# A change to a kernel

A Trainium2 kernel in Tile for eight cores. Each change is traced through the code before it is run; then its result is given, and at the end why.

## The inputs

From the reference program:

~~~python
D_MODEL = 1024
BATCH = 1
SEQ = 512
DEPTH = 1
GLA_HEADS = 4
GLA_DK_HEAD = 64
GLA_DV_HEAD = 128
GLA_DK = GLA_HEADS * GLA_DK_HEAD
GLA_DV = GLA_HEADS * GLA_DV_HEAD
GLA_GATE_RANK = 16
GLA_GATE_TAU = 16.0
GLA_CHUNK = 64
SWA_Q_HEADS = 8
SWA_KV_HEADS = 2
SWA_HEAD_DIM = 64
SWA_WINDOW = 128
SWA_BLOCK = 128
SWA_Q_DIM = SWA_Q_HEADS * SWA_HEAD_DIM
SWA_KV_DIM = SWA_KV_HEADS * SWA_HEAD_DIM
POOL_GROUPS = 4
POOL_GROUP_DIM = 128
POOL_DIM = POOL_GROUPS * POOL_GROUP_DIM
POOL_WINDOWS = (2, 4, 8, 16)
N_BRANCHES = 3
D_FF = 2816
CONV_WIDTH = 3
RMS_EPS = 1e-6
SPLIT_SIZES = (GLA_DK, GLA_DK, GLA_DV, GLA_GATE_RANK, GLA_DV,
               SWA_Q_DIM, SWA_KV_DIM, SWA_KV_DIM,
               POOL_DIM,
               N_BRANCHES * D_MODEL)
N_IN = sum(SPLIT_SIZES)
SPLIT_POINTS = tuple(int(v) for v in np.cumsum(SPLIT_SIZES)[:-1])
kernel_name = "hybrid_gla_swa_pool_gated_convffn"
_drawn_inputs = setup_float32
def setup_float32(seed: int = 0) -> dict:
    key = jax.random.key(0)
    ks = jax.random.split(key, 20)
    L = DEPTH
    def nrm(k, shape, scale):
        return jax.random.normal(k, shape, jnp.float32) * scale
    return {
        "x": nrm(ks[0], (BATCH, SEQ, D_MODEL), 1.0),
        "norm_mix_pre": 1.0 + nrm(ks[1], (L, D_MODEL), 0.05),
        "norm_mix_post": 1.0 + nrm(ks[2], (L, D_MODEL), 0.05),
        "norm_ffn_pre": 1.0 + nrm(ks[3], (L, D_MODEL), 0.05),
        "norm_ffn_post": 1.0 + nrm(ks[4], (L, D_MODEL), 0.05),
        "w_in": nrm(ks[5], (L, D_MODEL, N_IN), D_MODEL ** -0.5),
        "gla_w_gate_up": nrm(ks[6], (L, GLA_GATE_RANK, GLA_DK), GLA_GATE_RANK ** -0.5),
        "gla_b_gate": nrm(ks[7], (L, GLA_DK), 0.1),
        "gla_norm": 1.0 + nrm(ks[8], (L, GLA_DV), 0.05),
        "swa_sinks": nrm(ks[9], (L, SWA_Q_HEADS), 0.5),
        "pool_w": nrm(ks[10], (L, POOL_GROUPS, POOL_GROUP_DIM, POOL_GROUP_DIM), POOL_GROUP_DIM ** -0.5),
        "pool_scale": 1.0 + nrm(ks[11], (L, POOL_DIM), 0.05),
        "w_branch_gla": nrm(ks[12], (L, GLA_DV, D_MODEL), GLA_DV ** -0.5),
        "w_branch_swa": nrm(ks[13], (L, SWA_Q_DIM, D_MODEL), SWA_Q_DIM ** -0.5),
        "w_branch_pool": nrm(ks[14], (L, POOL_DIM, D_MODEL), POOL_DIM ** -0.5),
        "w_out": nrm(ks[15], (L, D_MODEL, D_MODEL), D_MODEL ** -0.5),
        "ffn_w_up": nrm(ks[16], (L, D_MODEL, 2 * D_FF), D_MODEL ** -0.5),
        "ffn_conv_w": nrm(ks[17], (L, CONV_WIDTH, 2 * D_FF), CONV_WIDTH ** -0.5),
        "ffn_conv_b": nrm(ks[18], (L, 2 * D_FF), 0.01),
        "ffn_w_down": nrm(ks[19], (L, D_FF, D_MODEL), D_FF ** -0.5),
    }
def setup_float32(seed=0):
    import zlib
    import numpy as np
    out = dict(_drawn_inputs(seed))
    spreads = {}
    factors = {'gla_b_gate': 2.819, 'swa_sinks': 6.667, 'ffn_conv_b': 6.866}
    for name, (base, spread) in spreads.items():
        noise = np.random.default_rng([zlib.crc32(name.encode()), seed]).standard_normal(out[name].shape)
        drawn = base * np.exp(spread * noise) if base else spread * noise
        out[name] = __import__('jax').numpy.asarray(drawn.astype(out[name].dtype))
    for name, factor in factors.items():
        out[name] = (out[name] * factor).astype(out[name].dtype)
    return out
def setup_inputs():
    return {k: jnp.asarray(v).astype(jnp.bfloat16) for k, v in setup_float32(0).items()}
~~~

## The kernel

This version passes the check below.

~~~python
from contextlib import ExitStack
import numpy as np
import ml_dtypes
import concourse.bass as bass
from concourse import mybir
from concourse.libnrt import CoreAddress, get_dma_mask_from_physical, logical_to_physical_core_id
BF = mybir.dt.bfloat16
F32 = mybir.dt.float32
ACT = mybir.ActivationFunctionType
ALU = mybir.AluOpType
AX = mybir.AxisListType
NPBF = ml_dtypes.bfloat16
G8 = [list(range(8))]
EPS = 1e-6
CLAMP = float(np.exp(40.0))
NEG = -1e30
def input_shard_spec():
    h = ("core_b", "hbm")
    return {
        "gla_w_gate_up": (None, None, h),
        "gla_b_gate": (None, h),
        "gla_norm": (None, h),
        "swa_sinks": (None, h),
        "pool_w": (None, h, None, None),
        "pool_scale": (None, h),
        "ffn_w_down": (None, ("core_a", "core_b", "hbm"), None),
    }
def early_table():
    i = np.arange(128)
    tri = (i[:, None] <= i[None, :]) / 16.0
    bmask = (i[:, None] // 32 == np.arange(4)[None, :]) * 1.0
    return np.concatenate([tri, bmask], 1).astype(NPBF)
def late_table():
    i = np.arange(128)
    comb = (i[:, None] // 4 == i[None, :] // 4) / 1024.0
    sel = np.zeros((128, 196))
    sel[i, 67 + 4 * (i % 16)] = 1.0
    return np.concatenate([comb, sel], 1).astype(NPBF)
def core_table():
    tabs = []
    i = np.arange(128)
    for pid in range(8):
        a, g = pid // 4, pid % 4
        w = (2, 4, 8, 16)[g]
        tp, t = i[:, None], i[None, :]
        mats = []
        for blk in range(2):
            tg = t + 128 * (2 * a + blk)
            cnt = np.minimum(tg + 1, w)
            D = ((tp <= t) & (t - tp < w)) / cnt - (tp == t)
            P = ((t + 128 - tp) < w) / cnt * (0.0 if (2 * a + blk) == 0 else 1.0)
            mats += [P, D]
        tabs.append(np.concatenate(mats, 1))
    return np.concatenate(tabs, 0).astype(NPBF)
def flag_table():
    return np.repeat(np.where(np.arange(8) >= 4, 0.0, -1e30), 128).reshape(1024, 1).astype(np.float32)
def kernel(tc, ins, outs):
    nc = tc.nc
    V, S, T, P, SY = nc.vector, nc.scalar, nc.tensor, nc.gpsimd, nc.sync
    x, out = ins["x"][0], outs[0][0]
    wiv = ins["w_in"][0].rearrange("(k p) n -> p k n", p=128)
    id_d = nc.inline_tensor(np.eye(128).astype(NPBF), "id_d")
    cst_d = nc.inline_tensor(early_table(), "cst_d")
    late_d = nc.inline_tensor(late_table(), "late_d")
    core_d = nc.inline_tensor(core_table(), "core_d")
    flag_d = nc.inline_tensor(flag_table(), "flag_d")
    with tc.sbuf_pool(name="sb", bufs=1) as sb, tc.psum_pool(name="pp", bufs=8) as pp, tc.manual_schedule(), ExitStack() as stack:
        def st(name, shape, dt=BF):
            return sb.tile(shape, dt, name=name)
        def ps(shape, dt=F32):
            sz = 512 if dt == F32 else 1024
            t = pp.tile([128, sz], dt, name="bank")
            n = int(np.prod(shape[1:]))
            v = t[:shape[0], 0:n]
            if len(shape) == 3:
                v = v.rearrange("p (a b) -> p a b", a=shape[1])
            elif len(shape) == 4:
                v = v.rearrange("p (a b c) -> p a b c", a=shape[1], b=shape[2])
            return v
        dst = [st(f"dst{i}", [128, 8, 32]) for i in range(3)]
        gts = [st(f"gts{i}", [128, 8, 64]) for i in range(3)]
        hg = [[st(f"hg{i}{j}", [128, 8, 2, 32]) for j in range(4)] if i == 0 else [st("hg1", [128, 8, 8, 32])] for i in range(2)]
        frec = [st(f"frec{i}", [128, 1024]) for i in range(4)]
        wbp, wbg, wbs = wb = [st(nm, [128, 4, 1024]) for nm in ("w_branch_pool", "w_branch_gla", "w_branch_swa")]
        yall = [wbp[:, 2 * a:2 * a + 2, :].rearrange("p k (r c) -> p (k r) c", c=256) for a in range(2)]
        shared = [t[:] for t in (*dst, *gts, *hg[0], *hg[1], *frec, wbp)]
        cc = stack.enter_context(tc.collective(replica_groups=G8, shared_outs=shared, sems=19))
        sems = iter(cc.sems)
        def exchange(o, i, acq, **kw):
            r = next(sems)
            n = cc.remote_dma_broadcast_einops(o, i, remote_sem=r, **kw)
            cc.wait_inc(r, n, acquire=[acq])
            return cc.last_trigger
        ident_t = st("ident_t", [128, 128])
        S.dma_start(out=ident_t[:], in_=id_d[:, :])
        ident = ident_t[:]
        S.preload_act_table_set("natural_log_exp_and_others")
        prm = st("prm", [26, 128])
        xt = [st(f"x{n}", [128, 1024]) for n in range(4)]
        for n in range(4):
            SY.dma_start(out=xt[n][:], in_=x[128 * n:128 * n + 128, :])
            if n == 0:
                SY.dma_start(out=prm[0:8, :], in_=ins["norm_mix_pre"][0].rearrange("(k p) -> k p", p=128))
        warm = st("warm", [128, 512])
        V.memset(warm[:], 0.0)
        epsc = st("epsc", [128, 1], F32)
        V.memset(epsc[:], EPS)
        onec = st("onec", [128, 1], F32)
        V.memset(onec[:], 1.0)
        lnq = st("lnq", [128, 1], F32)
        V.memset(lnq[:], float(np.log(0.125)))
        ln2 = st("ln2", [128, 1], F32)
        V.memset(ln2[:], float(np.log(2.0)))
        lnh = st("lnh", [128, 1], F32)
        V.memset(lnh[:], float(np.log(0.5)))
        on16 = st("on16", [128, 128])
        V.memset(on16[:], 1.0 / 16)
        onesd = st("onesd", [128, 128])
        V.memset(onesd[:], 1.0 / 1024)
        lowb = st("lowb", [128, 4, 32])
        V.memset(lowb[:], 0.0)
        V.memset(lowb[:, :, 16:17], 1.0)
        ek = st("ek", [128, 4, 128], F32)
        V.memset(ek[:], 0.0)
        qTz = st("qTz", [128, 2, 2, 128])
        V.memset(qTz[:], 0.0)
        qz = st("qz", [128, 2, 2, 128])
        V.memset(qz[:], 0.0)
        kh = st("kh", [128, 3, 2, 64])
        V.memset(kh[:, 2, 0, :], 0.0)
        us = st("us", [128, 2, 3, 514])
        V.memset(us[:, :, :, 0:2], 0.0)
        wr = st("wr", [128, 64])
        P.memset(wr[:], 0.0)
        pid = nc.partition_id()
        pa = pid // 4
        ph = pid % 4
        kv = (pid // 2) % 2
        flag = st("flag", [128, 1], F32)
        msk = st("msk", [128, 2, 2, 128])
        sink = st("sink", [128, 2], F32)
        nsink = st("nsink", [128, 2], F32)
        wg = st("wg", [128, 8, 400])
        SY.dma_start(out=wg[:, :, 192:208], in_=wiv[:, :, 1024:1040])
        SY.dma_start(out=wg[:, :, 0:64], in_=wiv[:, :, bass.ds(ph * 64 + 256, 64)])
        SY.dma_start(out=wg[:, :, 64:192], in_=wiv[:, :, bass.ds(ph * 128 + 512, 128)])
        cst = st("cst", [128, 132])
        SY.dma_start(out=cst[:], in_=cst_d[:, :])
        tri, bmask = cst[:, 0:128], cst[:, 128:132]
        SY.dma_start(out=wg[:, :, 208:272], in_=wiv[:, :, bass.ds(ph * 64, 64)])
        SY.dma_start(out=wg[:, :, 272:400], in_=wiv[:, :, bass.ds(ph * 128 + 1040, 128)])
        SY.dma_start(out=flag[:], in_=flag_d[bass.ds(pid * 128, 128), :])
        for b in range(4):
            P.dma_start(out=wr[32 * b:32 * b + 16, :], in_=ins["gla_w_gate_up"][0])
        for b in range(4):
            P.dma_start(out=wr[32 * b + 16:32 * b + 17, :], in_=ins["gla_b_gate"][:, :])
        P.dma_start(out=sink[:], in_=ins["swa_sinks"][0].partition_broadcast(128))
        w2 = st("w2", [128, 8, 384])
        SY.dma_start(out=w2[:, :, 128:192], in_=wiv[:, :, bass.ds(kv * 64 + 2064, 64)])
        SY.dma_start(out=w2[:, :, 192:256], in_=wiv[:, :, bass.ds(kv * 64 + 2192, 64)])
        SY.dma_start(out=w2[:, :, 256:384], in_=wiv[:, :, bass.ds(ph * 128 + 2320, 128)])
        SY.dma_start(out=w2[:, :, 0:128], in_=wiv[:, :, bass.ds(ph * 128 + 1552, 128)])
        wgate = st("wgate", [128, 8, 384])
        for i in range(2):
            SY.dma_start(out=wgate[:, 4 * i:4 * i + 4], in_=wiv[:, 4 * i:4 * i + 4, bass.ds(pid * 384 + 2832, 384)])
        ctab = st("ctab", [128, 512])
        SY.dma_start(out=ctab[:], in_=core_d[bass.ds(pid * 128, 128), :])
        poolw = st("poolw", [128, 128])
        SY.dma_start(out=poolw[:], in_=ins["pool_w"][0, 0])
        xo = st("xo", [64, 1024])
        for a in range(2):
            SY.dma_start(out=xo[32 * a:32 * a + 32, :], in_=x[bass.ds(pid * 32 + 256 * a, 32), :])
        thr = []
        def after(load, first):
            tc.add_manual_dep(load.ins, first.ins.name, mybir.DependencyInfo(mybir.DependencyClass.Sync, mybir.DependencyReason.DATA), reason="queue depth")
        def load(o, i):
            thr.append(SY.dma_start(out=o, in_=i))
            n = 4 if len(thr) <= 12 else 3
            if len(thr) > n:
                after(thr[-1], thr[-1 - n])
        cwr = st("cwr", [8, 352])
        tiny = [dict(out=prm[8 + 8 * i:16 + 8 * i, :], in_=ins[nm][0].rearrange("(k p) -> k p", p=128)) for i, nm in enumerate(("norm_mix_post", "norm_ffn_pre"))]
        tiny += [dict(out=prm[24 + i:25 + i, :], in_=ins[nm][:, :]) for i, nm in enumerate(("gla_norm", "pool_scale"))]
        for i, v in enumerate([ins["ffn_conv_w"][0, j] for j in range(3)] + [ins["ffn_conv_b"][0]]):
            tiny.append(dict(out=cwr[2 * i:2 * i + 2, :], in_=v.rearrange("(h c) -> h c", h=2)[:, bass.ds(pid * 352, 352)]))
        for nm, t in zip(("w_branch_pool", "w_branch_gla", "w_branch_swa"), wb):
            for k in range(4):
                load(t[:, k, :], ins[nm][0, 128 * k:128 * k + 128, :])
                if tiny:
                    SY.dma_start(**tiny.pop(0))
        wo = st("wo", [128, 8, 1024])
        for k in range(8):
            load(wo[:, k, :], ins["w_out"][0, 128 * k:128 * k + 128, :])
        def heat(n):
            o = ps([128, 512])
            for _ in range(n):
                T.matmul(o, warm[:, 0:128], warm[:], start=True, stop=True)
        heat(6)
        pt = ps([128, 8], BF)
        T.transpose(pt, prm[0:8, :], ident[0:8, 0:8])
        g_pre = st("g_pre", [128, 8], F32)
        V.tensor_copy(g_pre[:], pt)
        hT = st("hT", [128, 8, 512])
        ss0 = st("ss0", [128, 4], F32)
        rs0 = st("rs0", [128, 4], F32)
        junk = st("junk", [128, 1024])
        def xtr(n):
            p = ps([128, 8, 128], BF)
            for k in range(8):
                T.transpose(p[:, k, :], xt[n][:, 128 * k:128 * k + 128], ident)
            return p
        def evac(n, p):
            V.tensor_tensor(out=hT[:, :, 128 * n:128 * n + 128], in0=p, in1=g_pre[:].unsqueeze(2).to_broadcast([128, 8, 128]), op=ALU.mult)
        def rstd(lo, hi):
            S.activation(rs0[:, lo:hi], ss0[:, lo:hi], ACT.Ln, bias=epsc[:], scale=1.0 / 1024)
            S.activation(rs0[:, lo:hi], rs0[:, lo:hi], ACT.Exp, scale=-0.5)
        for n in range(3):
            p = xtr(n)
            if n < 2:
                heat(2)
            evac(n, p)
        pa3, pb3 = ps([128, 4, 128], BF), ps([128, 4, 128], BF)
        for k in range(8):
            T.transpose((pa3, pb3)[k // 4][:, k % 4, :], xt[3][:, 128 * k:128 * k + 128], ident)
        V.tensor_tensor(out=hT[:, 0:4, 384:512], in0=pa3, in1=g_pre[:, 0:4].unsqueeze(2).to_broadcast([128, 4, 128]), op=ALU.mult)
        for n in range(2):
            S.activation(junk[:], xt[n][:], ACT.Square, accum_out=ss0[:, n:n + 1])
        rstd(0, 2)
        for k in range(4):
            S.activation(hT[:, 4 + k, 384:512], pb3[:, k, :], ACT.Copy, scale=g_pre[:, 4 + k:5 + k])
        for n in range(2, 4):
            S.activation(junk[:], xt[n][:], ACT.Square, accum_out=ss0[:, n:n + 1])
        rstd(2, 4)
        hO = st("hO", [128, 8, 256])
        for i in range(2):
            V.tensor_copy(hO[:, :, 128 * i:128 * i + 128], hT[:, :, bass.ds(pa * 256 + 128 * i, 128)])
        bd = st("bd", [128, 4, 64])
        P.tensor_tensor(out=bd[:], in0=wr[:].unsqueeze(1).to_broadcast([128, 4, 64]), in1=bmask.unsqueeze(2).to_broadcast([128, 4, 64]), op=ALU.mult)
        rs0b = st("rs0b", [128, 4])
        P.tensor_copy(rs0b[:], rs0[:])
        P.tensor_scalar(out=nsink[:], in0=sink[:], scalar1=-1.0, scalar2=None, op0=ALU.mult)
        later = st("later", [128, 128])
        P.tensor_scalar(out=later[:], in0=tri, scalar1=16.0, scalar2=None, op0=ALU.mult)
        P.tensor_tensor(out=later[:], in0=later[:], in1=ident, op=ALU.subtract)
        P.tensor_scalar(out=msk[:, 0, 1], in0=later[:], scalar1=NEG, scalar2=None, op0=ALU.mult)
        P.tensor_scalar(out=msk[:, 1, 1], in0=later[:], scalar1=NEG, scalar2=None, op0=ALU.mult)
        P.tensor_scalar(out=msk[:, 1, 0], in0=later[:], scalar1=-NEG, scalar2=NEG, op0=ALU.mult, op1=ALU.add)
        P.tensor_scalar(out=msk[:, 0, 0], in0=msk[:, 1, 0], scalar1=flag[:], scalar2=None, op0=ALU.add)
        tris = st("tris", [128, 128])
        V.tensor_tensor(out=tris[:], in0=on16[:], in1=tri, op=ALU.subtract)
        lhs = [lambda k: hT[:, k, 0:128], lambda k: hT[:, k, 128:256], lambda k: hO[:, k, 0:128], lambda k: hO[:, k, 128:256]]
        def proj(b, w, lo, hi):
            o = ps([128, hi - lo])
            for k in range(8):
                T.matmul(o, lhs[b](k), w[:, k, lo:hi], start=k == 0, stop=k == 7)
            return o
        gz = hO[:].rearrange("p (i a) b -> p i (a b)", a=2)
        gsrc = st("gsrc", [128, 8, 3, 2, 32])
        gpos = [0]
        gps = []
        def fill(n):
            for _ in range(n):
                u = gpos[0]
                if u >= 24:
                    return
                i, k = u // 8, u % 8
                if k == 0:
                    gps.append(ps([128, 512]))
                T.matmul(gps[i], wgate[:, k, 128 * i:128 * i + 128], hT[:, k, :], start=k == 0, stop=k == 7)
                gpos[0] += 1
        rsb = st("rsb", [128, 4], F32)
        kvt = st("kvt", [128, 4, 192])
        qk = st("qk", [128, 2, 2, 64])
        rr = st("rr", [128, 2, 128])
        for h in range(2):
            o = ps([128, 2, 208])
            if h == 1:
                V.tensor_copy(rsb[:, 2:4], rs0[:, bass.ds(pa * 2, 2)])
            r = (rsb if h else rs0)[:, 2 * h:2 * h + 2]
            for b in range(2):
                for k in range(8):
                    T.matmul(o[:, b, :], lhs[2 * h + b](k), wg[:, k, 0:208], start=k == 0, stop=k == 7)
            if h == 1:
                o_own = o
            V.tensor_tensor(out=lowb[:, 2 * h:2 * h + 2, 0:16], in0=o[:, :, 192:208], in1=r.unsqueeze(2).to_broadcast([128, 2, 16]), op=ALU.mult)
            for b in range(2):
                S.activation(kvt[:, 2 * h + b], o[:, b, 0:192], ACT.Copy, scale=r[:, b:b + 1])
        kk, vv = kvt[:, :, 0:64], kvt[:, :, 64:192]
        oq = ps([128, 2, 192])
        def oqp(b, lo, hi):
            for k in range(lo, hi):
                T.matmul(oq[:, b, :], lhs[2 + b](k), wg[:, k, 208:400], start=k == 0, stop=k == 7)
        oqp(0, 0, 3)
        lt = ps([128, 128], BF)
        T.transpose(lt, lowb[:].rearrange("p a b -> p (a b)"), ident)
        lowT = st("lowT", [128, 128])
        V.tensor_copy(lowT[:], lt)
        V.tensor_tensor(out=qk[:, 1], in0=o_own[:, :, 0:64], in1=rsb[:, 2:4].unsqueeze(2).to_broadcast([128, 2, 64]), op=ALU.mult)
        lg = ps([128, 4, 64])
        oqp(0, 3, 8)
        T.matmul(lg, lowT[:], bd[:], start=True, stop=True)
        oqp(1, 0, 8)
        la = st("la", [128, 4, 64], F32)
        S.activation(la[:], lg, ACT.Abs)
        S.activation(la[:], la[:], ACT.Exp, scale=-1.0)
        S.activation(la[:], la[:], ACT.Ln, bias=onec[:])
        V.tensor_tensor(out=qk[:, 0], in0=oq[:, :, 0:64], in1=rsb[:, 2:4].unsqueeze(2).to_broadcast([128, 2, 64]), op=ALU.mult)
        V.tensor_tensor(out=rr[:], in0=oq[:, :, 64:192], in1=rsb[:, 2:4].unsqueeze(2).to_broadcast([128, 2, 128]), op=ALU.mult)
        o1 = ps([128, 2, 128])
        def o1p(i):
            for k in range(8):
                T.matmul(o1[:, i, :], lhs[1](k), w2[:, k, 128 + 128 * i:256 + 128 * i], start=k == 0, stop=k == 7)
        o1p(0)
        gg = st("gg", [128, 4, 64])
        pt = ps([128, 2, 128], BF)
        T.transpose(pt[:, 0, :], qk[:, 1].rearrange("p a b -> p (a b)"), ident)
        T.transpose(pt[:, 1, :], qk[:, 0].rearrange("p a b -> p (a b)"), ident)
        kq = st("kq", [128, 2, 128])
        V.scalar_tensor_tensor(out=gg[:], in0=lg, scalar=0.0, in1=la[:], op0=ALU.min, op1=ALU.subtract)
        kqp = pt
        sr = st("sr", [128, 2, 128], F32)
        w2s = st("w2s", [128, 3, 384])
        kd = st("kd", [128, 3, 2, 64])
        def w2evac(i, o, on_act):
            r = (rs0 if i == 0 else rsb)[:, i + 1:i + 2]
            off = 128 if i == 0 else 0
            if on_act:
                S.activation(w2s[:, i, off:384], o, ACT.Copy, scale=r)
            else:
                V.tensor_scalar(out=w2s[:, i, off:384], in0=o, scalar1=r, scalar2=None, op0=ALU.mult)
        def dup(i):
            V.tensor_copy(kd[:, i], w2s[:, i, 128:192].unsqueeze(1).to_broadcast([128, 2, 64]))
        o1p(1)
        bt = ps([128, 128])
        T.matmul(bt, gg[:, 2:4, :], tri, start=True, stop=True)
        ea = ps([128, 5, 64])
        for s, terms in enumerate((((tris, 0), (on16, 1)), ((tris, 0), (on16, 1), (on16, 2)), ((tris, 1),), ((tris, 1), (on16, 2)), ((tris, 2),))):
            for i, (m, b) in enumerate(terms):
                T.matmul(ea[:, s, :], m[:], gg[:, b, :], start=i == 0, stop=i == len(terms) - 1)
        bT = st("bT", [128, 128], F32)
        V.tensor_copy(bT[:], bt)
        rI = bT[:, 15::32]
        V.tensor_copy(kq[:], kqp)
        dq = st("dq", [128, 4, 32], F32)
        V.tensor_tensor(out=dq[:], in0=bT[:].rearrange("p (a b) -> p a b", a=4), in1=rI.unsqueeze(2).to_broadcast([128, 4, 32]), op=ALU.subtract)
        kt_ = st("kt_", [128, 4, 128])
        for i in range(4):
            S.activation(ek[:, i, 0:32 * i + 32], bT[:, 0:32 * i + 32], ACT.Exp, bias=bT[:, 15 + 32 * i:16 + 32 * i], scale=-1.0)
            if i == 0:
                S.activation(dq[:], dq[:], ACT.Exp, bias=ln2[:])
            V.scalar_tensor_tensor(out=kt_[:, i, :], in0=ek[:, i, :], scalar=CLAMP, in1=kq[:, 0, :], op0=ALU.min, op1=ALU.mult)
            if i == 1:
                for b in range(2):
                    r = slice(64 * b, 64 * b + 64)
                    V.scalar_tensor_tensor(out=qz[r, 0, b, :], in0=dq[r].rearrange("p a b -> p (a b)"), scalar=2 * CLAMP, in1=kq[r, 1, :], op0=ALU.min, op1=ALU.mult)
        ex = st("ex", [128, 5, 64], F32)
        S.activation(ex[:, 0:4, :], ea[:, 0:4, :], ACT.Exp, bias=flag[:])
        S.activation(ex[:, 4, :], ea[:, 4, :], ACT.Exp)
        V.tensor_tensor(out=kh[:, 0:2], in0=ex[:, 0:4, :].rearrange("p (b t) d -> p b t d", b=2),
                        in1=kk[:, 0:2, :].unsqueeze(2).to_broadcast([128, 2, 2, 64]), op=ALU.mult)
        V.tensor_tensor(out=kh[:, 2, 1, :], in0=ex[:, 4, :], in1=kk[:, 2, :], op=ALU.mult)
        eb = st("eb", [128, 128], F32)
        S.activation(eb[:], bT[:], ACT.Exp, bias=lnq[:])
        for b in range(2):
            r = slice(64 * b, 64 * b + 64)
            P.tensor_tensor(out=qz[r, 1, b, :], in0=eb[r], in1=kq[r, 1, :], op=ALU.mult)
        w2evac(0, o1.rearrange("p a b -> p (a b)"), True)
        o2 = proj(2, w2, 0, 384)
        w2evac(1, o2, True)
        at = ps([128, 2, 128])
        fill(1)
        for i in range(4):
            T.matmul(at[:, :, 32 * i:32 * i + 32], kt_[:, i, :], qz[:, 0, :, 32 * i:32 * i + 32], start=True, stop=True)
        atb = st("atb", [128, 2, 128])
        V.tensor_tensor(out=atb[:], in0=at, in1=tri.unsqueeze(1).to_broadcast([128, 2, 128]), op=ALU.mult)
        s2 = ps([128, 128])
        fill(1)
        for i in range(3):
            T.matmul(s2, kh[:, i].rearrange("p a b -> p (a b)"), vv[:, i, :], start=i == 0, stop=i == 2)
        S2 = st("S2", [128, 128])
        V.tensor_copy(S2[:], s2)
        o3 = ps([128, 384])
        def o3p(lo, hi):
            for k in range(lo, hi):
                T.matmul(o3, lhs[3](k), w2[:, k, 0:384], start=k == 0, stop=k == 7)
        o3p(0, 4)
        og = ps([128, 2, 128])
        for b in range(2):
            T.matmul(og[:, b, :], atb[:, b, :], vv[:, 2 + b, :], start=True, stop=False)
            T.matmul(og[:, b, :], qz[:, 1, b, :], S2[:], start=False, stop=True)
        dup(0)
        dup(1)
        ssg = st("ssg", [128, 2], F32)
        for b in range(2):
            S.activation(junk[:, 0:128], og[:, b, :], ACT.Square, accum_out=ssg[:, b:b + 1])
        S.activation(ssg[:], ssg[:], ACT.Ln, bias=epsc[:], scale=1.0 / 128)
        S.activation(ssg[:], ssg[:], ACT.Exp, scale=-0.5, bias=lnh[:])
        S.preload_act_table_set("exp_and_others")
        S.activation(sr[:], rr[:], ACT.Tanh, scale=0.5)
        o3p(4, 8)
        kT = st("kT", [128, 3, 128])
        pt = ps([128, 3, 128], BF)
        for i in range(2):
            T.transpose(pt[:, i, :], kd[:, i].rearrange("p a b -> p (a b)"), ident)
        T.transpose(pt[:, 2, :], w2s[:, 1, 0:128], ident)
        V.tensor_copy(kT[:, 0:2], pt[:, 0:2, :])
        V.tensor_copy(qTz[0:64, 0, 0, :], pt[0:64, 2, :])
        V.tensor_copy(qTz[64:128, 0, 1, :], pt[64:128, 2, :])
        w2evac(2, o3, False)
        dup(2)
        P.tensor_scalar(out=sr[:], in0=sr[:], scalar1=1.0, scalar2=None, op0=ALU.add)
        P.tensor_tensor(out=sr[:], in0=sr[:], in1=rr[:], op=ALU.mult)
        sc = [None, None]
        kTf = kT[:].rearrange("p a b -> p (a b)")
        dp = ps([128, 2, 128])
        dps = st("dps", [128, 2, 128])
        def scores(b):
            sc[b] = ps([128, 2, 256])
            for hh in range(2):
                T.matmul(sc[b][:, hh, :], qTz[:, b, hh, :], kTf[:, 128 * b:128 * b + 256], start=True, stop=True)
        def pooled(b):
            for i in range(2):
                T.matmul(dp[:, b, :], w2s[:, b + i, 256:384], ctab[:, 256 * b + 128 * i:128 + 256 * b + 128 * i], start=i == 0, stop=i == 1)
        mx = st("mx", [128, 2, 2], F32)
        sm = [ek[:].rearrange("p (h a) b -> p h (a b)", h=2), st("sm", [128, 2, 256], F32)[:]]
        nm = st("nm", [128, 2, 2], F32)
        es = st("es", [128, 2, 2], F32)
        pb = st("pb", [128, 2, 2, 256])
        den = st("den", [128, 2, 2], F32)
        def softmax(b):
            for hh in range(2):
                V.tensor_tensor_reduce(out=sm[b][:, hh], in0=sc[b][:, hh, :], in1=msk[:, b].rearrange("p a k -> p (a k)"), scale=1.0, scalar=NEG,
                                       op0=ALU.add, op1=ALU.max, accum_out=mx[:, b, hh:hh + 1])
            V.scalar_tensor_tensor(out=nm[:, b, :], in0=mx[:, b, :], scalar=-0.125, in1=nsink[:], op0=ALU.mult, op1=ALU.min)
            for hh in range(2):
                S.activation(pb[:, b, hh, :], sm[b][:, hh], ACT.Exp, bias=nm[:, b, hh:hh + 1], scale=0.125, accum_out=den[:, b, hh:hh + 1])
        fill(3)
        scores(0)
        softmax(0)
        fill(4)
        pt = ps([128, 2, 128], BF)
        T.transpose(pt[:, 0, :], kd[:, 2].rearrange("p a b -> p (a b)"), ident)
        T.transpose(pt[:, 1, :], w2s[:, 2, 0:128], ident)
        V.tensor_copy(kT[:, 2], pt[:, 0, :])
        V.tensor_copy(qTz[0:64, 1, 0, :], pt[0:64, 1, :])
        V.tensor_copy(qTz[64:128, 1, 1, :], pt[64:128, 1, :])
        pc = ps([128, 26], BF)
        T.transpose(pc, prm[:], ident[0:26, 0:26])
        pcol = st("pcol", [128, 26], F32)
        g_post, g_ffn, gcol = pcol[:, 8:16], pcol[:, 16:24], pcol[:, 24:26]
        V.tensor_copy(pcol[:], pc)
        pooled(0)
        pooled(1)
        scores(1)
        V.tensor_copy(dps[:], dp)
        softmax(1)
        fill(3)
        yp = ps([128, 256])
        T.matmul(yp, poolw[:], dps[:], start=True, stop=True)
        rbp = ps([128, 512])
        for n in range(4):
            T.matmul(rbp[:, 128 * n:128 * n + 128], rs0b[:, n:n + 1].to_broadcast([128, 128]), ident, start=True, stop=True)
        rb = st("rb", [128, 512], F32)
        V.tensor_tensor(out=es[:], in0=nm[:], in1=sink[:].unsqueeze(1).to_broadcast([128, 2, 2]), op=ALU.add)
        S.activation(es[:], es[:], ACT.Exp)
        S.copy(rb[:], rbp)
        def gate(i):
            V.tensor_tensor(out=gz[:, i, :], in0=gps[i], in1=rb[:], op=ALU.mult)
            S.activation(gsrc[:, :, i, :, :].rearrange("p s a j -> p a s j"), gz[:, i].rearrange("p (a s j) -> p a s j", a=2, s=8), ACT.Tanh, scale=0.5)
        ogb = st("ogb", [128, 2, 128])
        for b in range(2):
            V.scalar_tensor_tensor(out=ogb[:, b, :], in0=og[:, b, :], scalar=ssg[:, b:b + 1], in1=sr[:, b, :], op0=ALU.mult, op1=ALU.mult)
        pTs = st("pTs", [128, 8, 128])
        for b in range(2):
            pT = ps([128, 4, 128], BF)
            for hh in range(2):
                for kb in range(2):
                    T.transpose(pT[:, 2 * hh + kb, :], pb[:, b, hh, 128 * kb:128 * kb + 128], ident)
            if b == 0:
                fill(4)
                V.tensor_copy(pTs[:, 0:4], pT)
            else:
                S.copy(pTs[:, 4:8], pT)
                gate(0)
        pt = ps([128, 2, 128], BF)
        for b in range(2):
            T.transpose(pt[:, b, :], ogb[:, b, :], ident)
        src = [st(f"src{i}", [128, 256]) for i in range(3)]
        def a2a(i):
            exchange(dst[i][:], src[i][:].rearrange("p (s j) -> p s j", s=8), dst[i][:], rearrange="R p s j -> s p R j")
        V.tensor_scalar(out=src[0][:].rearrange("p (b t) -> p b t", b=2), in0=pt, scalar1=gcol[:, 0:1], scalar2=None, op0=ALU.mult)
        a2a(0)
        S.activation(src[2][:], yp, ACT.Copy, scale=gcol[:, 1:2])
        a2a(2)
        V.tensor_tensor(out=den[:], in0=den[:], in1=es[:], op=ALU.add)
        V.reciprocal(den[:], den[:])
        os_ = ps([128, 4, 64])
        fill(2)
        for b in range(2):
            for hh in range(2):
                for kb in range(2):
                    T.matmul(os_[:, 2 * b + hh, :], pTs[:, 4 * b + 2 * hh + kb, :], w2s[:, b + kb, 192:256], start=kb == 0, stop=kb == 1)
        ob = st("ob", [128, 4, 64])
        V.tensor_tensor(out=ob[:], in0=os_, in1=den[:].rearrange("p a b -> p (a b)").unsqueeze(2).to_broadcast([128, 4, 64]), op=ALU.mult)
        def send_gate(i):
            V.tensor_scalar(out=gsrc[:, :, i], in0=gsrc[:, :, i], scalar1=0.5, scalar2=0.5, op0=ALU.mult, op1=ALU.add)
            return exchange(gts[i][:], gsrc[:, :, i].rearrange("p s n j -> p s (n j)"), gts[i][:], rearrange="R p s u -> s p R u")
        fill(2)
        pt = ps([128, 2, 128], BF)
        for b in range(2):
            T.transpose(pt[:, b, :], ob[:, 2 * b:2 * b + 2].rearrange("p a b -> p (a b)"), ident)
        fill(24)
        V.tensor_copy(src[1][:].rearrange("p (b t) -> p b t", b=2), pt)
        a2a(1)
        send_gate(0)
        gate(1)
        gate(2)
        send_gate(1)
        e2 = send_gate(2)
        wu = st("wu", [128, 8, 2, 352])
        late = st("late", [128, 324])
        wuv = ins["ffn_w_up"][0].rearrange("(k p) n -> p k n", p=128)
        for i in range(2):
            for hf in range(2):
                ld = SY.dma_start(out=wu[:, 4 * i:4 * i + 4, hf, :], in_=wuv[:, 4 * i:4 * i + 4, bass.ds(pid * 352 + 2816 * hf, 352)])
                if i + hf == 0:
                    after(ld, e2)
            if i == 0:
                SY.dma_start(out=late[:], in_=late_d[:, :])
        sel = late[:, 128:324]
        mb = st("mb", [128, 8, 64])
        bq = st("bq", [128, 3, 8, 64])
        mq = st("mq", [128, 24, 64])
        for b, w in ((0, wbg), (2, wbp), (1, wbs)):
            for dh in range(2):
                o = ps([128, 4, 64])
                for d in range(4):
                    for h in range(4):
                        T.matmul(o[:, d, :], w[:, h, 512 * dh + 128 * d:512 * dh + 128 * d + 128], dst[b][:, h::4, :], start=h == 0, stop=h == 3)
                S.copy(bq[:, b, 4 * dh:4 * dh + 4], o)
        bqf = bq[:].rearrange("p b d t -> p (b d) t")
        def prod(i, b):
            c0 = 8 * b + (i - 8 * b) % 3
            V.tensor_tensor(out=mq[:, c0:8 * b + 8:3], in0=bqf[:, c0:8 * b + 8:3], in1=gts[i][:, (c0 - i) // 3:(8 * b + 7 - i) // 3 + 1], op=ALU.mult)
        prod(0, 0)
        prod(0, 2)
        prod(1, 0)
        prod(1, 2)
        S.preload_act_table_set("natural_log_exp_and_others")
        pt = ps([128, 8, 64], BF)
        for k in range(8):
            T.transpose(pt[:, k, :], xo[:, 128 * k:128 * k + 128], ident[0:64, 0:64])
        xT = st("xT", [128, 8, 64])
        S.copy(xT[:], pt)
        cps = ps([128, 3, 8], BF)
        for m in range(3):
            sz = 128 if m < 2 else 96
            T.transpose(cps[0:sz, m, :], cwr[:, 128 * m:128 * m + sz], ident[0:8, 0:8])
        cw = st("cw", [128, 3, 4, 2], F32)
        S.copy(cw[:, 0:2].rearrange("p m i h -> p m (i h)"), cps[:, 0:2])
        S.copy(cw[0:96, 2].rearrange("p i h -> p (i h)"), cps[0:96, 2])
        mr = st("mr", [128, 8, 64])
        prod(0, 1)
        prod(1, 1)
        for b in (0, 2, 1):
            prod(2, b)
        hs = [slice(0, 4), slice(4, 8)]
        for h in range(2):
            V.tensor_tensor(out=mr[:, hs[h]], in0=mq[:, 0:8][:, hs[h]], in1=mq[:, 16:24][:, hs[h]], op=ALU.add)
        for h in range(2):
            V.tensor_tensor(out=mb[:, hs[h]], in0=mr[:, hs[h]], in1=mq[:, 8:16][:, hs[h]], op=ALU.add)
        heat(4)
        ow = ps([128, 8, 64])
        T.matmul(ow, warm[:, 0:128], warm[:], start=True, stop=False)
        for k in range(8):
            for d in range(8):
                T.matmul(ow[:, d, :], wo[:, k, 128 * d:128 * d + 128], mb[:, k, :], start=False, stop=(k, d) == (7, 7))
        ts = [slice(0, 32), slice(32, 64)]
        def bc(c):
            return c.unsqueeze(2).to_broadcast([128, 8, 32])
        def bt8(c):
            return c[:].unsqueeze(1).to_broadcast([128, 8, 32])
        def msum(src_):
            r = ps([128, 32])
            for k in range(8):
                T.matmul(r, onesd, src_[:, k, :], start=k == 0, stop=k == 7)
            return r
        def ln(r, m):
            t = st(f"{r}l", [128, 32], F32)
            S.activation(t[:], m, ACT.Ln, bias=epsc[:])
            return t
        def rsq(r, t):
            o = st(r, [128, 32])
            S.activation(o[:], t[:], ACT.Exp, scale=-0.5)
            return o
        sq = [st(f"sq{i}", [128, 8, 32]) for i in range(4)]
        mgn = [st(f"mgn{a}", [128, 8, 32]) for a in range(2)]
        x2g = [st(f"x2g{a}", [128, 8, 32]) for a in range(2)]
        hsrc = [st(f"hsrc{a}", [128, 8, 32]) for a in range(2)]
        x2b = st("x2b", [128, 8, 64])
        for a in range(2):
            S.activation(sq[a][:], ow[:, :, ts[a]], ACT.Square)
        for a in range(2):
            V.tensor_tensor(out=mgn[a][:], in0=ow[:, :, ts[a]], in1=bc(g_post), op=ALU.mult)
        m1 = [msum(sq[a]) for a in range(2)]
        rs = [rsq(f"rs{a}", ln(f"rs{a}", m1[a])) for a in range(2)]
        eng = (V, P)
        def unit(a):
            eng[a].tensor_tensor(out=mgn[a][:], in0=mgn[a][:], in1=bt8(rs[a]), op=ALU.mult)
        def add(a):
            eng[a].tensor_tensor(out=x2b[:, :, ts[a]], in0=mgn[a][:], in1=xT[:, :, ts[a]], op=ALU.add)
        def gain(a):
            V.tensor_tensor(out=x2g[a][:], in0=x2b[:, :, ts[a]], in1=bc(g_ffn), op=ALU.mult)
        def send_ffn(a):
            V.tensor_tensor(out=hsrc[a][:], in0=x2g[a][:], in1=bt8(rs2), op=ALU.mult)
            for j, g in enumerate(hg[a]):
                n = 8 // len(hg[a])
                e = exchange(g[:].rearrange("p r k t -> p r (k t)"), hsrc[a][:, n * j:n * j + n].rearrange("p k t -> p (k t)"), g[:], repeat="R p f -> S p R f")
            return e
        heat(4)
        unit(0)
        add(0)
        V.tensor_tensor(out=sq[2][:], in0=x2b[:, :, ts[0]], in1=x2b[:, :, ts[0]], op=ALU.mult)
        m2 = msum(sq[2])
        heat(2)
        unit(1)
        add(1)
        x2t = xt[3][0:64, :]
        xp = [ps([64, 4, 128], BF) for _ in range(2)]
        rs2 = rsq("rs20", ln("rs20", m2))
        gain(0)
        send_ffn(0)
        S.activation(sq[3][:], x2b[:, :, ts[1]], ACT.Square)
        for k in range(8):
            T.transpose(xp[k // 4][:, k % 4, :], x2b[:, k, :], ident)
        m2 = msum(sq[3])
        rs2 = rsq("rs21", ln("rs21", m2))
        gain(1)
        e3 = send_ffn(1)
        S.copy(x2t[:, 0:512], xp[0].rearrange("p a b -> p (a b)"))
        V.tensor_copy(x2t[:, 512:1024], xp[1].rearrange("p a b -> p (a b)"))
        wd = st("wd", [128, 3, 1024])
        wdd = ins["ffn_w_down"][0]
        for m in range(3):
            sz = 128 if m < 2 else 96
            ld = SY.dma_start(out=wd[0:sz, m, :], in_=wdd[128 * m:128 * m + sz, :])
            if m == 0:
                after(ld, e3)
        g_fin = st("g_fin", [128, 256])
        SY.dma_start(out=g_fin[:], in_=ins["norm_ffn_post"][0].rearrange("(q c) -> q c", q=4).unsqueeze(0).to_broadcast([32, 4, 256]))
        x2o = st("x2o", [128, 2, 256])
        for a in range(2):
            SY.dma_start(out=x2o[:, a], in_=x2t[32 * a:32 * a + 32, :].rearrange("t (q c) -> t q c", q=4))
        S.preload_act_table_set("gelu_apprx_tanh_and_others")
        heat(2)
        gT = [st(f"gT{a}", [128, 3, 256]) for a in range(2)]
        cv = [[st(f"cv{i}_{j}", [128, 256]) for i in range(5)] for j in range(2)]
        fsrc = xt
        def conv(a, m, previous):
            sz = 128 if m < 2 else 96
            def mm(o, hf, k):
                T.matmul(o, wu[:, k, hf, 128 * m:128 * m + sz], (hg[a][k // 2][:, :, k % 2, :] if a == 0 else hg[a][0][:, :, k, :]), start=k == 0, stop=k == 7)
            last = (a, m) == (1, 2)
            if last:
                o = [ps([128, 256]) for _ in range(2)]
                for hf in range(2):
                    for k in range(8):
                        mm(o[hf][0:sz], hf, k)
            elif a + m == 0:
                o = [ps([128, 256]) for _ in range(2)]
                for kh in range(4):
                    for hf in range(2):
                        for k in range(2 * kh, 2 * kh + 2):
                            mm(o[hf], hf, k)
            else:
                ob2 = ps([128, 2, 256])
                o = [ob2[:, hf, :] for hf in range(2)]
                for hf in range(2):
                    for k in range(8):
                        mm(o[hf][0:sz], hf, k)
            base = 2 + 256 * a
            c = cv[(3 * a + m) % 2]
            def tap(hf):
                S.activation(c[2 * hf][0:sz], o[hf][0:sz], ACT.Identity, scale=cw[0:sz, m, 2, hf:hf + 1], bias=cw[0:sz, m, 3, hf:hf + 1])
            if last:
                gelu(*previous)
                for hf in range(2):
                    S.copy(us[0:sz, hf, m, base:base + 256], o[hf][0:sz])
                    tap(hf)
                out_copy(0, 1, 0, True)
            else:
                if a + m == 0:
                    for hf in range(2):
                        S.copy(us[0:sz, hf, m, base:base + 256], o[hf][0:sz])
                else:
                    S.copy(us[0:sz, :, m, base:base + 256], ob2[0:sz])
                if previous:
                    gelu(*previous)
                for hf in range(2):
                    tap(hf)
            for hf in range(2):
                c0, c1 = c[2 * hf], c[2 * hf + 1]
                V.scalar_tensor_tensor(out=c1[0:sz], in0=us[0:sz, hf, m, base - 1:base + 255], scalar=cw[0:sz, m, 1, hf:hf + 1],
                                       in1=c0[0:sz], op0=ALU.mult, op1=ALU.add)
                V.scalar_tensor_tensor(out=c0[0:sz], in0=us[0:sz, hf, m, base - 2:base + 254], scalar=cw[0:sz, m, 0, hf:hf + 1],
                                       in1=c1[0:sz], op0=ALU.mult, op1=ALU.add)
        def gelu(a, m):
            sz = 128 if m < 2 else 96
            c = cv[(3 * a + m) % 2]
            S.activation(c[4][0:sz], c[0][0:sz], ACT.Gelu_apprx_tanh)
            V.tensor_tensor(out=gT[a][0:sz, m, :].rearrange("p (h s j) -> p s h j", h=2, s=8), in0=c[4][0:sz].rearrange("p (s h j) -> p s h j", s=8, h=2),
                            in1=c[2][0:sz].rearrange("p (s h j) -> p s h j", s=8, h=2), op=ALU.mult)
        dacc = {}
        def down(a, nn, lo, hi, cols=(0, 1)):
            for c in cols:
                if lo == 0:
                    dacc[a, nn, c] = ps([128, 512])
                for m in range(lo, hi):
                    sz = 128 if m < 2 else 96
                    T.matmul(dacc[a, nn, c], gT[a][0:sz, m, 128 * nn:128 * nn + 128], wd[0:sz, m, 512 * c:512 * c + 512], start=m == 0, stop=m == 2)
        def out_copy(a, nn, c, on_act):
            (S.copy if on_act else V.tensor_copy)(fsrc[2 * a + nn][:, 512 * c:512 * c + 512], dacc[a, nn, c])
        def send(a, nn):
            f = fsrc[2 * a + nn]
            t = frec[2 * a + nn]
            exchange(t[:], f[:], t[:], rearrange="R (S j) c -> S (R j) c")
        fps, fgs, sfs, rfs = {}, {}, {}, {}
        ysrc = [st(f"ysrc{a}", [128, 256]) for a in range(2)]
        for a in range(2):
            fgs[a], sfs[a], rfs[a] = st(f"fg{a}", [128, 256], F32), st(f"sf{a}", [128, 1], F32), st(f"rf{a}", [128, 1], F32)
        def fsum(a, nn):
            fps[a, nn] = ps([128, 256])
            for cq in range(4):
                q = nn * 64 + cq
                T.matmul(fps[a, nn], sel[:, 67 - q:195 - q], frec[2 * a + nn][:, 256 * cq:256 * cq + 256], start=cq == 0, stop=cq == 3)
        half = [slice(0, 64), slice(64, 128)]
        def fin_square(a, nn):
            r, f = half[nn], fps[a, nn]
            S.activation(junk[r, 0:256], f[r], ACT.Square, accum_out=sfs[a][r])
            V.tensor_tensor(out=fgs[a][r], in0=f[r], in1=g_fin[r], op=ALU.mult)
        def fin_mean(a, nn):
            r = half[nn]
            fps[a, nn, 1] = ps([128, 1])
            T.matmul(fps[a, nn, 1], comb[r, :], sfs[a][r], start=True, stop=True)
        def fin_ln(a, nn):
            r = half[nn]
            S.activation(rfs[a][r], fps[a, nn, 1][r], ACT.Ln, bias=epsc[r])
        def fin_out(a, nn):
            r = half[nn]
            S.activation(rfs[a][r], rfs[a][r], ACT.Exp, scale=-0.5)
            V.scalar_tensor_tensor(out=ysrc[a][r], in0=fgs[a][r], scalar=rfs[a][r], in1=x2o[r, a, :], op0=ALU.mult, op1=ALU.add)
        def finish():
            pieces = [(a, r, next(sems)) for a in range(2) for r in half]
            for arm in tc.SwitchCoreId([mybir.EngineType.Pool, mybir.EngineType.SP], n=128):
                rank = arm.logical % 8
                def phys(k):
                    return logical_to_physical_core_id(arm.logical - rank + k, arm.node_id_4)
                root = CoreAddress.from_physical(phys(0))
                masks = [get_dma_mask_from_physical(phys(k), phys(0)) for k in range(8)]
                for a, r, sem in pieces:
                    cc.remote_dma(yall[a][r, rank, :], ysrc[a][r, :], remote_sem=sem, pid=root.pnc, routing_id=root.rid, dma_engine_mask=masks[rank])
                if rank == 0:
                    for a, r, sem in pieces:
                        cc.wait_inc(sem, sum(m.bit_count() for m in masks), acquire=[yall[a][r]])
                        ov = out[256 * a:256 * a + 256, :].rearrange("(r h j) (q c) -> (h j q) r c", r=8, h=2, q=4)
                        SY.dma_start(out=ov[r], in_=yall[a][r])
        comb = st("comb", [128, 128], F32)
        V.tensor_copy(comb[:], late[:, 0:128])
        tiles = [(a, m) for a in range(2) for m in range(3)]
        for i in range(5):
            conv(*tiles[i], tiles[i - 1] if i else None)
        down(0, 0, 0, 3)
        out_copy(0, 0, 0, True)
        out_copy(0, 0, 1, True)
        send(0, 0)
        down(0, 1, 0, 3, (0,))
        conv(*tiles[5], tiles[4])
        down(0, 1, 0, 3, (1,))
        down(1, 0, 0, 2)
        down(1, 1, 0, 2, (0,))
        gelu(*tiles[5])
        S.preload_act_table_set("natural_log_exp_and_others")
        out_copy(0, 1, 1, False)
        send(0, 1)
        down(1, 0, 2, 3)
        out_copy(1, 0, 0, True)
        out_copy(1, 0, 1, False)
        send(1, 0)
        down(1, 1, 2, 3, (0,))
        down(1, 1, 0, 3, (1,))
        out_copy(1, 1, 0, False)
        out_copy(1, 1, 1, True)
        send(1, 1)
        fsum(0, 0)
        fin_square(0, 0)
        fsum(0, 1)
        fin_mean(0, 0)
        fin_square(0, 1)
        fsum(1, 0)
        fin_ln(0, 0)
        fin_out(0, 0)
        fin_mean(0, 1)
        fin_square(1, 0)
        fsum(1, 1)
        fin_ln(0, 1)
        fin_out(0, 1)
        fin_mean(1, 0)
        fin_square(1, 1)
        fin_mean(1, 1)
        fin_ln(1, 0)
        fin_out(1, 0)
        fin_ln(1, 1)
        fin_out(1, 1)
        finish()
~~~

## The check

Each version is built for the chip and then run in the instruction-level simulator with its race detector on. The run must end, and the outputs must be finite and agree with the reference within bounds. A version can fail by a data race, a semaphore race, a deadlock, NaN or inf, wrong values, a read of memory that it has not written, or a refusal by the build. The simulator fills memory that was never written with NaN and refuses most reads of bytes that still belong to an earlier tile. Tile gives a tile its slot at its first write; tiles of one tag take their slots in the order in which the code first writes them, while other ready work may be reordered; a deadlock over slots is found when the kernel is built.

## Change 1, to the kernel above

~~~diff
--- before.py
+++ after.py
@@ -161,15 +161,13 @@
         SY.dma_start(out=w2[:, :, 256:384], in_=wiv[:, :, bass.ds(ph * 128 + 2320, 128)])
         SY.dma_start(out=w2[:, :, 0:128], in_=wiv[:, :, bass.ds(ph * 128 + 1552, 128)])
         wgate = st("wgate", [128, 8, 384])
-        for i in range(2):
-            SY.dma_start(out=wgate[:, 4 * i:4 * i + 4], in_=wiv[:, 4 * i:4 * i + 4, bass.ds(pid * 384 + 2832, 384)])
+        SY.dma_start(out=wgate[:], in_=wiv[:, :, bass.ds(pid * 384 + 2832, 384)])
         ctab = st("ctab", [128, 512])
         SY.dma_start(out=ctab[:], in_=core_d[bass.ds(pid * 128, 128), :])
         poolw = st("poolw", [128, 128])
         SY.dma_start(out=poolw[:], in_=ins["pool_w"][0, 0])
         xo = st("xo", [64, 1024])
-        for a in range(2):
-            SY.dma_start(out=xo[32 * a:32 * a + 32, :], in_=x[bass.ds(pid * 32 + 256 * a, 32), :])
+        SY.dma_start(out=xo[:].rearrange("(a t) c -> a t c", a=2), in_=x.rearrange("(a t) c -> a t c", a=2)[:, bass.ds(pid * 32, 32), :])
         thr = []
         def after(load, first):
             tc.add_manual_dep(load.ins, first.ins.name, mybir.DependencyInfo(mybir.DependencyClass.Sync, mybir.DependencyReason.DATA), reason="queue depth")
~~~

### Trace

1. Hunk by hunk.
 - `wgate`: two loads of `[128, 4, 384]` become one load of `[128, 8, 384]`, on the same tile, queue and columns.
 - `xo`: two loads of 32 partitions become one load. Its destination is `xo[:].rearrange("(a t) c -> a t c", a=2)` and its source is `x.rearrange("(a t) c -> a t c", a=2)[:, bass.ds(pid * 32, 32), :]`.
 - No PSUM bank, pool tag, tile size or exchange semaphore changes.

2. `wgate` coverage. The old trips wrote k 0..3 and then k 4..7; the new load writes k 0..7. The columns are `pid * 384 + 2832`. For pid 0 they are 2832..3215, and for pid 7 they are 5520..5903. `N_IN` is 256+256+512+16+512+512+128+128+512+3072 = 5904, so the last column is in bounds.

3. `wgate` legality. Both sides have shape [128, 8, 384]. Dim 0 on the SBUF side steps one partition, and later dims stay inside the row. There are 128*8 = 1024 runs of 768 bytes, or 64 per engine over 16 engines, far below the 65,535 limit. The first reader is `T.matmul(gps[i], wgate[:, k, ...], hT[:, k, :], ...)` in `fill`, which Tile makes wait for the single load.

4. `xo` source. `x` is [512, 1024], and its view is [2, 256, 1024]. For pid 0, a=0 takes rows 0..31 and a=1 takes rows 256..287. For pid 3 the rows are 96..127 and 352..383. For pid 7 they are 224..255 and 480..511. These are exactly the rows `pid * 32 + 256 * a` of the old loop, so the source is right and in bounds.

5. `xo` destination shape. The tile is [64, 1024], viewed as [2, 32, 1024], and the element count is 65,536 on both sides. By flat indexing (a, t, c) means partition 32a + t, which is the intended placement.

6. Does the DMA address it that way? Dim 0 of the pattern is `a`, stepping 32 partitions, count 2. Dim 1 is `t`, stepping one whole partition, count 32. Dim 2 is `c`. The Trainium skill's DMA page says an SBUF-side pattern whose non-leading dim steps whole partitions builds and runs but mis-addresses: the DGE takes the partition from dim 0 only and applies later steps inside that partition's row. Its example, `(k p) f -> p k f`, orders the dims differently, but the stated rule covers any later dim.

7. Could the pair (a, t) collapse into one partition dim? On the SBUF side alone 32 rows times one row is contiguous. On the DRAM side a steps 256 rows while t covers 32, so a and t cannot merge there. A matched three-dim copy therefore keeps t separate. The exemption for a destination walked through a shape register is not evident: `pid` here sets only a source offset.

8. Bytes under that rule. A row of `xo` is 1024 bf16 = 2048 bytes. For a=0, t=0 lands at partition 0, byte 0 of the tile; t=1 lands at partition 0, byte 2048, already past the tile; t=16 lands at byte 32,768; t=31 lands at byte 63,488. For a=1 the same happens in partition 32. Thus only partitions 0 and 32 of `xo` receive their rows; partitions 1..31 and 33..63 receive nothing.

9. Reader: `T.transpose(pt[:, k, :], xo[:, 128 * k:128 * k + 128], ident[0:64, 0:64])` reads all 64 partitions. No other line writes `xo`, so 62 of them are never written. The result goes through `S.copy(xT[:], pt)` into `add(a)` and then into every later value.

10. Stray bytes. About 62 KiB past the tile in two partitions belongs to other tiles. Tile's tracking knows only the access to `xo`, so those writes are unordered with their owners. Which owner is hit first cannot be formed from the printed lines.

11. Remaining places. The later `load` chain uses `thr`, which neither load joins, so its depth counts of 4 and 3 stand. No call of `after` names either load. The removed loops carried no explicit wait.

12. Weighing. `wgate` is sound. The `xo` destination breaks the partition rule, leaving 62 partitions unwritten before the transpose reads them. Stray overwrites could be reported as a race instead, and a flat reading of the pattern by the simulator would let the version pass. The forecast is a read of unwritten memory at the `xo` transpose, held with moderate confidence.

Verdict before the run: it reads memory that it has not written, or goes out of bounds (chance of passing: 40 in 100).

### Result

The version read memory that it had not written, or went out of bounds.

~~~text
concourse.bass_interp.WorkerFailure: Worker process crashed during simulation: 1 (exit code 1), 2 (exit code 1), 3 (exit code 1), 4 (exit code 1), 5 (exit code 1), 6 (exit code 1), 7 (exit code 1), 8 (exit code 1)
Worker 1 raised ValueError: xo_207: access pattern [[32768, 2], [1, 32768]] at element offset 0, with 2-byte elements, spans bytes [0, 65536) of each partition, counted from the tensor's first byte there, but the tensor's bytes there are [0, 2048). On trn2 a run past the end does not wrap into the next partition: it lands on whatever is allocated after the tensor in the same one. Keep the access inside the tensor, or allocate one tensor that covers the whole range
(The other workers' errors are in this exception's `raised`, and on stderr.)
~~~

## Trying a fix

Steps 6 and 8 found this: `[[32768, 2], [1, 32768]]` is `a` over `t` and `c` merged, so each partition's span is bytes [0, 65536) against 2048 present. The repair can put all 64 partitions in dim 0; `out=xo[:]` does so and keeps one load.

~~~diff
--- before.py
+++ after.py
@@ -168,5 +168,5 @@
         SY.dma_start(out=poolw[:], in_=ins["pool_w"][0, 0])
         xo = st("xo", [64, 1024])
-        SY.dma_start(out=xo[:].rearrange("(a t) c -> a t c", a=2), in_=x.rearrange("(a t) c -> a t c", a=2)[:, bass.ds(pid * 32, 32), :])
+        SY.dma_start(out=xo[:], in_=x.rearrange("(a t) c -> a t c", a=2)[:, bass.ds(pid * 32, 32), :])
         thr = []
         def after(load, first):
~~~

The destination becomes 64 partitions of 1024 elements, inside the tile, and the source still yields rows in the order 32a + t. The two shapes now differ, [64, 1024] against [2, 32, 1024], at equal counts of 65,536. The `g_fin` and `x2o` loads already pair [128, 256] with [32, 4, 256], so acceptance is likely. The remaining risk is how the runtime offset and the two-way source split are lowered. Chance of passing: 86 in 100.

The patched version passed the check.

The run confirms that one load with all 64 partitions in dim 0 is accepted, that a [2, 32, 1024] source may feed a [64, 1024] destination, and that the values agree. It also passes the single `wgate` load. The patched version was not run on a chip. The patch cures the fault, adds no order and gives up no part of the change. No other printed line needs mending.

## Why change 1 failed

The Trainium skill's DMA page gives the deciding rule: an SBUF-side pattern takes its partitions from dim 0 only, and later dims stay inside that partition's row. Before the change, `xo[32 * a:32 * a + 32, :]` kept dim 0 at steps of one partition. On a chip the changed load would likely do harm too (not run): by the same page such a DMA builds, runs and lands in unrelated SBUF bytes.

The trace in hindsight. The verdict named the right class of failure. Step 6 decided it by the dim-0 rule, and step 8 gave the arithmetic. Step 7 is false where it says that a three-dim copy keeps `t` separate: the message shows `t` and `c` merged into one run, although `a` and `t` indeed stay apart. The result settles the doubt in step 12: the simulator does not read the pattern flat. Step 12's forecast of the place is also false: the access of the load itself is refused, before any read of unwritten partitions by `T.transpose` is reported. The stray overwrites of steps 10 and 12 were not reported as a race, and the patched version has none from this load because it stays inside `xo`. Step 2's and step 3's approval of the merged `wgate` load agrees with the passing run, which contains it.

To carry over. For the SBUF side of any DMA, for instance after a `rearrange` that splits the partition axis of a tile, check that only dim 0 steps partitions, and compare the bytes that the remaining dims span with one row of the tile. Only a destination walked through a DGE shape register may step partitions in later dims.
